# A change to a kernel

A Trainium2 kernel in raw Bass. Each change is traced through the code before it is run; then its result is given, and at the end why.

## The inputs

From the reference program:

~~~python
D_MODEL = 1024
BATCH = 1
SEQ = 512
DEPTH = 1
EPS = 1e-6
NEG_INF = -1e30
FORCE_SCORE = 1e4
N_BRANCH = 3
GMLP_WIDTH = 1024
GMLP_GROUPS = 4
GMLP_GROUP_DIM = GMLP_WIDTH // GMLP_GROUPS
GMLP_CHUNK = 128
NSA_HEADS = 16
NSA_KV_GROUPS = 4
NSA_HEAD_DIM = 64
NSA_HPG = NSA_HEADS // NSA_KV_GROUPS
NSA_Q_WIDTH = NSA_HEADS * NSA_HEAD_DIM
NSA_KV_WIDTH = NSA_KV_GROUPS * NSA_HEAD_DIM
CMP_BLOCK = 32
CMP_STRIDE = 16
CMP_HIDDEN = 256
SEL_BLOCK = 64
SEL_TOP_N = 16
WINDOW = 512
NSA_Q_CHUNK = 64
RNN_WIDTH = 1024
RNN_HEADS = 16
RNN_HEAD_DIM = RNN_WIDTH // RNN_HEADS
CONV_WIDTH = 4
LRU_C = 8.0
D_FF = -(-8 * D_MODEL // (3 * 256)) * 256
IN_SPLITS = (GMLP_WIDTH, GMLP_WIDTH, NSA_Q_WIDTH, 6 * NSA_KV_WIDTH, N_BRANCH * NSA_HEADS, RNN_WIDTH, RNN_WIDTH, N_BRANCH * D_MODEL)
D_IN = sum(IN_SPLITS)
DEPTH_2 = 2
ATT_PATTERNS = ((128, 1), (512, 4), (2048, 16))
N_ATT_GROUPS = 3
ATT_HEADS_PER_GROUP = 4
ATT_HEAD_DIM = 128
ATT_OUT = ATT_HEADS_PER_GROUP * ATT_HEAD_DIM
def setup_inputs(seed=0):
    out = dict(first_inputs(seed))
    for name, value in second_inputs(seed + 1).items():
        if name != "x":
            out[name + "_2"] = value
    return out
def setup_inputs(seed=0):
    import zlib
    import numpy as np
    out = dict(_drawn_inputs(seed))
    spreads = {}
    factors = {'gmlp_ln_g': 2.895,
     'gmlp_ln_b': 3.111,
     'nsa_pe_k': 8.0,
     'rnn_ba': 6.623,
     'rnn_bx': 4.555,
     'norm_w_2': 8.0,
     'b_ada_2': 8.0,
     'ret_gn_w_2': 8.0,
     'final_norm_w_2': 5.71}
    for name, (base, spread) in spreads.items():
        noise = np.random.default_rng([zlib.crc32(name.encode()), seed]).standard_normal(out[name].shape)
        drawn = base * np.exp(spread * noise) if base else spread * noise
        out[name] = __import__('jax').numpy.asarray(drawn.astype(out[name].dtype))
    for name, factor in factors.items():
        out[name] = (out[name] * factor).astype(out[name].dtype)
    return out
~~~

## The kernel

This version passes the check below. Parts that the changes do not touch are left out, as marked.

~~~python
from contextlib import ExitStack
from typing import NamedTuple
import numpy as np
import concourse.bass as bass
from concourse import mybir
ALU = mybir.AluOpType
ACT = mybir.ActivationFunctionType
F32 = mybir.dt.float32
F32R = mybir.dt.float32r
BF16 = mybir.dt.bfloat16
I32 = mybir.dt.int32
AX = mybir.AxisListType.X
P = 128
SEQ = 512
TB = SEQ // P
DM = 1024
KT = DM // P
W = 512
EPS = 1e-6
NEG = -1e30
GROUPS, HPG, DH = 4, 4, 64
CMP_L, CMP_S = 32, 16
NCMP = (SEQ - CMP_L) // CMP_S + 1
# ... lines 24 to 29 left out
AH = 4
NG = 3
RES = 4
RH, RD = 4, 256
# ... lines 34 to 44 left out
ADA_KT = 2
# ... lines 46 to 50 left out
NSA_OWN, LAYER_OWN, ATT_OWN, RET_OWN = 69, TB, 2, 9
# ... lines 52 to 63 left out
def C(**kw):
    return Counts(**kw)
MERGE = [("gate", C(g=1, u0=1, s=4)), ("proj", C(g=1, u1=1))]
STEPS = [
    ("vecs", C(u0=1)),
    ("norm1", C(u0=1, u1=1, h=4, l=4)),
    ("nsa", 2, [("q", C(g=1, u0=1)), ("k", C(g=1, u1=1)), ("v", C(g=1, u0=1)),
                ("att", C(u0=1, u1=1, h=4, l=4))]),
    ("merge_b", 2, MERGE),
    ("gmlp_v", C(g=2, u0=1, u1=1)),
    ("gmlp_w", C(u0=1)),
    ("gmlp_u0", C(g=1, u0=1, u1=1, s=4, l=4)),
    ("gmlp_u1", C(g=1, u0=1, u1=1, s=4, l=4)),
    ("merge_a", 2, MERGE),
    ("rnn_x", C(g=2, u0=1, u1=1)),
    ("rnn_gates0", C(u0=1, u1=1)),
    ("rnn_gates1", C(u0=1, u1=1)),
    ("rnn_g0", C(g=1, u0=1, s=4, l=4)),
    ("rnn_g1", C(g=1, u1=1, s=4, l=4)),
    ("merge_c", 2, MERGE),
    ("w_o", C(g=2, u0=1, u1=1, h=4, l=4)),
    ("norm2", C(u0=1, u1=1, h=4, l=4)),
    ("ffn", 2, [("up", 2, [("a", C(g=1, u0=1, s=2, l=2)), ("b", C(g=1, u1=1, s=2, l=2))]),
                ("down", C(g=2, u0=1, u1=1)), ("ada", C(u0=1))]),
    ("ffn_up0", C(g=1, u0=1, s=2, l=2)),
    ("ffn_up1", C(g=1, u1=1, s=2, l=2)),
    ("ffn_up2", C(g=1, u0=1, s=2, l=2)),
    ("ffn_down", C(g=2, u0=1, u1=1)),
# ... lines 92 to 103 stand in the diff
]
MERGED = {"merge_b": 0, "merge_a": 8, "merge_c": 16, "merge_att": 24, "merge_ret": 32}
MERGED_PER_LAYER = 16
ROWS = {n: TB * k for k, n in enumerate(("norm1", "norm2", "layer", "layer1", "final"))}
ROWS["final"] = ROWS["layer"] + TB * LAYERS
POSTS = {"post1": 0, "post2": TB}
GAINS = {n: k for k, n in enumerate(("norm1", "post1", "norm2", "post2", "final"))}
GAIN_SLOT = {"norm1": 3, "post1": 0, "norm2": 1, "post2": 2, "final": 3}
VARS = {"norm1": 0, "gmlp": TB, "norm2": TB + 1, "layer": 2 * TB + 1}
LAYER_VARS = TB + RH
VARS["final"] = VARS["layer"] + LAYERS * LAYER_VARS
def lay_out(steps, start, prefix, table):
    at = start
    for step in steps:
# ... lines 118 to 120 left out
        else:
            name, turns, body = step
            inner = {}
            end = lay_out(body, at, prefix + name + ".", inner)
            per = end.plus(at, -1)
# ... lines 126 to 131 left out
def at(name, *turns):
    c, strides = TABLE[name]
    for per, turn in zip(strides, turns, strict=True):
        c = c.plus(per, turn)
    return c
class Chain:
    def __init__(self, eng, sem, turn=0, per=0):
        self.eng, self.sem, self.base, self.per, self.n = eng, sem, turn * per, per, 0
    def put(self, ins):
        ins.then_inc(self.sem, 1)
        self.n += 1
    def sync(self):
        self.eng.wait_ge(self.sem, self.base + self.n)
    def link(self, ins):
        self.put(ins)
        self.sync()
    def end(self):
        assert not self.per or self.per == self.n, f"{self.sem}: {self.n} steps, not {self.per}"
def build(nc, a):
    ctx = ExitStack()
    with ctx:
# ... lines 153 to 157 left out
        w_split = sb("w_split", [P, 2, 2, 4, W], F32R)
        h_act = sb("h_act", [P, 2, KT, SEQ], F32R)
        y_act = sb("y_act", [P, 2, KT, SEQ], F32R)
# ... lines 161 to 164 left out
        merged = sb("merged", [P, KT, SEQ])
        R5 = sb("R5", [P, 2304])
        gate_bc = sb("gate_bc", [P, DM])
        cs_tab = sb("cs_tab", [P, 2, SEQ])
        vecs = sb("vecs", [P, V_END])
        cb = sb("cb", [P, B_END], BF16)
# ... lines 171 to 176 stand in the diff
        X1 = xres[:, :, :].rearrange("p a b -> p (a b)")
        w1 = [R0[:, :].rearrange("p (l n) -> p l n", l=16), X1.rearrange("p (l n) -> p l n", l=16)]
        qT = R2[:, 0:2048].rearrange("p (h t) -> p h t", h=HPG)
        kT = R2[:, 2048:3072].rearrange("p (b t) -> p b t", b=2)
        Vt = R2[:, 3072:4096].rearrange("p (t n) -> p t n", t=TB)
        M1 = merged[:, :, :].rearrange("p a b -> p (a b)")
# ... lines 183 to 206 left out
        qa = R0[:, 0:1536].rearrange("p (g t) -> p g t", g=NG)
        ka = R0[:, 1536:3072].rearrange("p (g t) -> p g t", g=NG)
# ... lines 209 to 211 left out
        zs = R2[:, 1536:3584].rearrange("p (h t) -> p h t", h=AH)
        ya = R2[:, 3584:4096]
        rq = R0[:, 0:2048].rearrange("p (a t) -> p a t", a=4)
        Am = R0[:, 2048:4096].rearrange("p (a t) -> p a t", a=4)
        vv = R2[:, 0:1024].rearrange("p (t n) -> p t n", t=TB)
        zt = R2[:, 1024:2048].rearrange("p (t n) -> p t n", t=TB)
        yr = R2[:, 2048:3072].rearrange("p (t n) -> p t n", t=TB)
# ... lines 219 to 221 left out
        st6 = small[:, 8:56]
        mv = small[:, 56:64]
# ... lines 224 to 234 left out
        set_free = [sem("set0_free"), sem("set1_free")]
        ada_in = [sem(f"ada_in{n}") for n in range(ADA_PARTS)]
        x_in = [sem(f"x_in{tb}") for tb in range(TB)]
        (w_hi, w_lo, first_half_done, bank_done, staged, stage_used, hi_made, act_lo, params_in,
         w1_in, vecs_ps, vecs_ready, x_ready, xn_ready, ss_ready, tr_done, gain_in, merged_ready) = [
            sem(n) for n in """w_hi w_lo first_half_done bank_done staged stage_used hi_made act_lo
# ... lines 241 to 257 left out
        (aq_ready, ak_ready, av_ready, za_ready, a_s, a_mx, a_exp, a_fac, a_p, a_t, a_pta, a_ptd,
         a_o) = [sem(n) for n in """aq_ready ak_ready av_ready za_ready a_s a_mx a_exp a_fac a_p a_t
            a_pta a_ptd a_o""".split()]
        (ret_in, rprod, rot_ready, vz_ready, rs_ps, am_ready, ro_ps, yr_dve, yr_mul, yr_ready, rtr_ps,
         out_done) = [sem(n) for n in """ret_in rprod rot_ready vz_ready rs_ps am_ready ro_ps
# ... lines 263 to 270 left out
        v_done = sem("v_done")
# ... lines 272 to 275 left out
        def _(sp):
            weights = a["weights"]
            for half in range(2):
                sp.dma_start(raw[:, half, :, :].rearrange("p t n -> p (t n)"),
                             weights[0, half]).then_inc(raw_in[half], 16)
            with sp.Fori(1, TOTAL.g) as g:
                for half in range(2):
                    sp.wait_ge(w_lo, 2 * g + half - 1)
                    sp.dma_start(raw[:, half, :, :].rearrange("p t n -> p (t n)"),
                                 weights[bass.ds(g, 1), half, :, :].rearrange("a p n -> (a p) n")
                                 ).then_inc(raw_in[half], 16)
            for half in range(2):
                sp.wait_ge(w_lo, 2 * TOTAL.g + half - 1)
                sp.dma_start(raw[:, half, 0, 0:8], weights[0, half, :, 0:8]).then_inc(raw_in[half], 16)
                sp.wait_ge(raw_in[half], 16 * (TOTAL.g + 1))
# ... lines 291 to 295 left out
        def _(pool):
# ... lines 297 to 300 left out
            for name, lo, rows in VEC_ROWS:
                pool.dma_start(stage[lo:lo + rows, 0, 0:P], a[name]).then_inc(params_in, 16)
# ... lines 303 to 337 left out
            pool.wait_ge(act_lo, at("merge_b.gate", 0).l)
            pool.memset(R5[:, 0:2048], 0.0).then_inc(bd_zero, 1)
            pool.wait_ge(bd_zero, 1)
            for n, name in enumerate(("rnn_wa", "rnn_wx")):
                for two in range(2):
                    lo = two * 64
# ... lines 344 to 351 left out
            pool.wait_ge(act_lo, at("merge_c.gate", 0).l)
# ... lines 353 to 356 left out
            def load_ada(panel, part):
                pool.dma_start(ada_w[part].rearrange("p k n -> p (k n)"),
                               a["w_ada"][bass.ds(ADA_PARTS * panel + part, 1), :, :].rearrange("a p n -> (a p) n")
                               ).then_inc(ada_in[part], 16)
# ... lines 361 to 364 left out
            with pool.Fori(0, LAYERS * ADA_PANELS - 1) as panel:
                for part in range(ADA_PARTS):
                    pool.wait_ge(ada_used, ADA_PARTS * panel + part + 1)
                    load_ada(panel + 1, part)
            with pool.Fori(0, LAYERS) as l:
# ... lines 370 to 379 left out
                with pool.Fori(0, RH) as h:
                    it = RH * l + h
                    pool.wait_ge(y_ready, AH * l + AH)
# ... lines 383 to 393 left out
                    pool.wait_ge(vz_ready, 2 * it + 2)
                    for tb in range(TB):
                        pool.wait_ge(yr_dve, TB * it + tb + 1)
                        pool.tensor_tensor(yr[:, tb, :], yr[:, tb, :], gn_bc, ALU.mult).then_inc(yr_mul, 1)
# ... lines 398 to 403 left out
        def _(act):
            def split_hi(g, half):
                act.wait_ge(raw_in[half], 16 * g + 16)
                if not (isinstance(g, int) and g == 0):
                    act.wait_ge(*((first_half_done, g) if half == 0 else (bank_done, 4 * g)))
                act.activation(w_split[:, 0, half, :, :], raw[:, half, :, :], ACT.Copy).then_inc(w_hi, 1)
            def release(s, sem_, value):
                act.wait_ge(sem_, value)
                act.sem_inc(set_free[s], 1)
# ... lines 413 to 427 left out
            def norm_tail(k, rows, before=lambda: None):
                root(k, TB - 1)
                before()
                for tb in range(TB):
                    act.wait_ge(tr_done, rows + tb + 1)
                    act.activation(h_act[:, 0, :, tb * P:(tb + 1) * P],
                                   PS[:, 2 * tb:2 * tb + 2, :].rearrange("p b (k t) -> p (b k) t", t=P),
                                   ACT.Copy).then_inc(hi_made, 1)
# ... lines 436 to 449 left out
            def skip(c):
                split_hi(c.g + 1, 0)
                split_hi(c.g + 1, 1)
            def gate_tiles(c, S, func, n=4, before=4, slot0=0):
                split_hi(c.g + 1, 0)
                act.wait_ge(stage_used, c.s + 4 - before)
                for j in range(n):
                    act.wait_ge(bank_done, 4 * c.g + j + 1)
                    act.activation(stage[:, slot0 + j, :], PS[:, 4 * S + j, :], func).then_inc(staged, 1)
# ... lines 459 to 465 left out
            def merged_hi(c, tiles):
                act.wait_ge(merged_ready, tiles)
                act.wait_ge(bank_done, 4 * c.g)
                for q in range(4):
                    act.activation(h_act[:, 0, 2 * q:2 * q + 2, :], merged[:, 2 * q:2 * q + 2, :],
                                   ACT.Copy).then_inc(hi_made, 1)
# ... lines 472 to 475 left out
            act.activation(vecs[:, :], PS[:, 0, 0:V_END], ACT.Copy).then_inc(vecs_ready, 1)
# ... lines 477 to 481 left out
            act.activation(nc8, c8, ACT.Exp, scale=-1.0).then_inc(lam_exp, 1)
# ... lines 483 to 486 left out
            act.activation(vecs[:, V_C:V_C + KT], vecs[:, V_C:V_C + KT], ACT.Silu).then_inc(cond_ready, 1)
            with act.Fori(0, 2) as gp:
                c = at("nsa.q", gp)
                split_hi(c.g + 1, 0)
                for j in range(4):
                    act.wait_ge(bank_done, 4 * c.g + j + 1)
                    act.activation(qT[:, j, :], PS[:, j, :], ACT.Copy, scale=DH ** -0.5).then_inc(q_ready, 1)
# ... lines 494 to 505 left out
                for j in range(2):
                    act.wait_ge(bank_done, 4 * c.g + 3 + j)
                    act.activation(kT[:, j, :], PS[:, 6 + j, :], ACT.Copy).then_inc(k_ready, 1)
# ... lines 509 to 513 left out
                act.activation(Vt, PS[:, 0:4, 0:256], ACT.Copy).then_inc(v_ready, 1)
# ... lines 515 to 523 left out
                act.activation(R5[0:NCMP, 536:664], PS[0:NCMP, 6, 0:128], ACT.Copy).then_inc(kcvc_ready, 1)
# ... lines 525 to 533 left out
                def o_hi(hp):
                    act.wait_ge(o_ps, 4 * gp + hp + 1)
                    act.activation(y_act[:, 0, bass.ds(4 * gp + hp, 1), :], PS[:, 6:7, :],
                                   ACT.Copy).then_inc(hi_made, 1)
                exps(0)
                exps(1)
                for i in range(ITEMS):
# ... lines 541 to 543 left out
                    if i % 8 == 0:
                        act.wait_ge(pct_ps, 8 * gp + i // 8 + 1)
                        act.activation(PcT[0:NCMP, :], PS[0:NCMP, 7, :], ACT.Copy).then_inc(pct_ready, 1)
                    if b == 0:
                        act.wait_ge(t_ready, ITEMS * gp + i + 1)
                        nk = (qb + 1) * P
                        act.activation(PTn[:, i % 4, 0:nk], PS[:, 4, 0:nk], ACT.Copy).then_inc(pt_act, 1)
# ... lines 551 to 566 left out
            act.activation(wsT, PS[:, 0, :].rearrange("p (g s) -> p g s", g=4), ACT.Copy).then_inc(gw_ready, 1)
# ... lines 568 to 574 left out
            for n in range(2):
                split_hi(c.g + n + 1, 0)
                for j in range(4):
                    act.wait_ge(bank_done, 4 * (c.g + n) + j + 1)
                    act.activation(xrT[:, 4 * n + j, :], PS[:, 4 * n + j, :], ACT.Copy).then_inc(rx_ready, 1)
                release(n, rx_ready, 4 * n + 4)
                split_hi(c.g + n + 1, 1)
            for n in range(2):
# ... lines 583 to 589 left out
                for f in range(4):
                    act.activation(xrT[:, 4 * n + f, :], rT[:, f, :], ACT.Exp,
                                   scale=nc8[:, 4 * n + f:4 * n + f + 1]).then_inc(rg_exp, 1)
                act.wait_ge(rg_exp, 4 * n + 4)
                for f in range(4):
                    act.activation(rT[:, f, :], rT[:, f, :], ACT.Tanh,
                                   scale=c8[:, 4 * n + f:4 * n + f + 1]).then_inc(rg_tanh, 1)
# ... lines 597 to 607 left out
            for tb in range(TB):
                act.wait_ge(bank_done, 4 * c.g + tb + 1)
                act.activation(row0[:, tb, 0:W], PS[:, tb, :], ACT.Copy).then_inc(mo_ready, 1)
# ... lines 611 to 613 left out
            def evac(tb):
                act.wait_ge(bank_done, 4 * (c.g + 1) + tb + 1)
                act.activation(row0[:, tb, W:2 * W], PS[:, 4 + tb, :], ACT.Copy).then_inc(mo_ready, 1)
                act.wait_ge(mo_ready, TB + tb + 1)
                if tb == TB - 1:
                    act.sem_inc(set_free[1], 1)
# ... lines 620 to 622 left out
            def up(c, S):
                gate_tiles(c, S, ACT.Silu, n=2, before=6, slot0=2 * S)
            with act.Fori(0, 2) as ch:
                with act.Fori(0, 2) as i:
# ... lines 627 to 629 left out
                skip(c)
                skip(c.plus(C(g=1)))
# ... lines 632 to 634 left out
            skip(c)
            split_hi(c.g + 2, 0)
            post_head(POSTS["post2"], VARS["layer"], lambda tb: act.wait_ge(fo_ready, tb + 1))
            with act.Fori(0, LAYERS) as l:
                act.wait_ge(mod_ps, 2 * l + 1)
                act.activation(R2[:, 0:2 * DM], PS[:, 0:4, :].rearrange("p a b -> p (a b)"),
                               ACT.Copy).then_inc(mod_ready, 1)
                release(0, mod_ready, 2 * l + 1)
                def gate_rows():
                    act.wait_ge(mod_ps, 2 * l + 2)
                    act.activation(gate_bc[:, :], PS[:, 4:6, :].rearrange("p a b -> p (a b)"),
                                   ACT.Copy).then_inc(mod_ready, 1)
                    release(1, mod_ready, 2 * l + 2)
                norm_tail(VARS["layer"] + LAYER_VARS * l, ROWS["layer"] + TB * l, gate_rows)
                split_hi(at("layer.za", l).g, 1)
                c = at("layer.za", l)
# ... lines 651 to 663 stand in the diff
                            act.wait_ge(bank_done, 4 * c.g + g + 1)
                            act.activation(to[:, g, :].rearrange("p (r i) -> p r i", r=RES),
                                           PS[:, 4 * S + g, :].rearrange("p (i r) -> p r i", r=RES),
                                           ACT.Copy, scale=scale).then_inc(done, 1)
                        release(S, done, NG * it + NG)
                        split_hi(c.g + 1, 1)
# ... lines 670 to 674 left out
                    def pt_evac(r):
                        act.wait_ge(a_t, RES * it + r + 1)
                        act.activation(PTa[r % 2][:, 0:W], PS[:, 4, :], ACT.Copy).then_inc(a_pta, 1)
                    exps(0)
                    exps(1)
                    c = at("layer.head.v", l, h)
                    split_hi(c.g + 1, 0)
                    for r in range(RES):
                        act.wait_ge(bank_done, 4 * c.g + r + 1)
                        act.activation(va[:, :, r, :], PS[:, 4 + r, 0:NG * P].rearrange("p (g n) -> p g n", g=NG),
                                       ACT.Copy).then_inc(av_ready, 1)
                    release(1, av_ready, RES * it + RES)
                    exps(2)
                    exps(3)
                    pt_evac(0)
                    release(0, a_exp, RES * it + RES)
                    for r in range(1, RES):
# ... lines 692 to 714 stand in the diff
                skip(c)
                split_hi(c.g + 2, 0)
                norm_head(VARS["layer"] + LAYER_VARS * (l + 1),
                          lambda tb: act.wait_ge(x_ready, 2 * TB + TB * l + tb + 1))
            split_hi(TOTAL.g, 1)
            root(VARS["final"], TB - 1)
        @block.vector
        def _(dve):
            def split_lo(g, half):
                dve.wait_ge(w_hi, 2 * g + half + 1)
                dve.tensor_tensor(w_split[:, 1, half, :, :], raw[:, half, :, :],
                                  w_split[:, 0, half, :, :].bitcast(F32), ALU.subtract).then_inc(w_lo, 1)
            def skip(c):
                split_lo(c.g + 1, 0)
                split_lo(c.g + 1, 1)
            def low(dst, src, high):
                dve.tensor_tensor(dst, src, high.bitcast(F32), ALU.subtract).then_inc(act_lo, 1)
            def release(s, sem_, value):
                dve.wait_ge(sem_, value)
                dve.sem_inc(set_free[s], 1)
# ... lines 735 to 741 left out
            def norm_tail(own, k, rows, gain, done, c=None):
                def row(tb):
                    dve.wait_ge(dev_ready, k + tb + 1)
                    own.link(dve.reciprocal(rstd[:, tb:tb + 1], rstd[:, tb:tb + 1]))
                    dve.scalar_tensor_tensor(row0[:, tb, :], xres[:, tb, :], rstd[:, tb:tb + 1], gain,
                                             ALU.mult, ALU.mult).then_inc(done, 1)
                def lo(tb):
# ... lines 749 to 780 left out
            def modulation(l):
# ... lines 782 to 784 left out
                dve.tensor_copy(mod_cols[:, :, 2 * KT:], ada[:, bass.ds(l, 1), 2 * KT:]).then_inc(mod_cols_ready, 1)
# ... lines 786 to 788 left out
            def merge(name, sem_own, first, tiles, *turns):
                with dve.Fori(0, 2) as n:
                    own = Chain(dve, sem_own, n if not turns else 2 * turns[0] + n, 0 if first else 4)
# ... lines 792 to 796 left out
                    for j in range(4):
                        dve.wait_ge(bank_done, 4 * c.g + j + 1)
                        dve.wait_ge(staged, c.s - 3 + j)
                        to = merged[:, bass.ds(4 * n + j, 1), :]
# ... lines 801 to 803 left out
                        else:
                            own.link(dve.tensor_tensor(stage[:, j, :], PS[:, 4 + j, :], stage[:, j, :], ALU.mult))
                            dve.tensor_tensor(to, to, stage[:, j:j + 1, :], ALU.add).then_inc(merged_ready, 1)
# ... lines 807 to 858 left out
            with dve.Fori(0, 2) as gp:
# ... lines 860 to 870 left out
                for b in range(2):
                    ins = dve.tensor_tensor(Pc4[:, b], scores[:, b], over(0)[:, b], ALU.subtract)
# ... lines 873 to 901 left out
                def o_lo(hp):
                    dve.wait_ge(hi_made, c.h + hp + 1)
                    to = bass.ds(4 * gp + hp, 1)
# ... lines 905 to 935 left out
            dve.tensor_scalar(rstd, mv[:, 1:8:2], EPS, None, ALU.add).then_inc(var_ready, 1)
# ... lines 937 to 958 left out
            for n in range(2):
                split_lo(c.g + n + 1, 0)
                split_lo(c.g + n + 1, 1)
                for j in range(4):
# ... lines 963 to 968 left out
                    for back in (1, 2, 3):
                        ins = dve.scalar_tensor_tensor(xcT[:, fb, back:], xrT[:, fb, 0:SEQ - back], tap(3 - back),
# ... lines 971 to 989 left out
            for n in range(2):
# ... lines 991 to 997 left out
                dve.wait_ge(act_lo, c.l + 4)
# ... lines 999 to 1022 left out
            def ada_panel(own, layer, panel):
                to = ada_acc[:, bass.ds(panel, 1), :]
                for kt in range(KT):
                    part, k = kt // ADA_KT, kt % ADA_KT
                    if k == 0:
                        dve.wait_ge(ada_in[part], 16 * (ADA_PANELS * layer + panel + 1))
# ... lines 1029 to 1033 left out
            def add_down(c, n, S):
                split_lo(c.g + n + 1, 0)
                for tb in range(TB):
                    dve.wait_ge(bank_done, 4 * (c.g + n) + tb + 1)
                    part = row0[:, tb, n * W:(n + 1) * W]
                    ins = dve.tensor_tensor(part, PS[:, 4 * S + tb, :], part, ALU.add)
                ins.then_inc(set_free[S], 1)
# ... lines 1041 to 1071 left out
            def add(tb):
                dve.wait_ge(bank_done, 4 * (c.g + 1) + tb + 1)
                part = row0[:, tb, W:2 * W]
                dve.tensor_tensor(part, PS[:, tb, :], part, ALU.add).then_inc(fo_ready, 1)
                dve.wait_ge(fo_ready, tb + 1)
                if tb == TB - 1:
                    dve.sem_inc(set_free[0], 1)
            post_head(own, POSTS["post2"], ROWS["layer"], gains[:, GAIN_SLOT["post2"], :], add)
            with dve.Fori(0, LAYERS) as l:
# ... lines 1081 to 1087 left out
                with dve.Fori(0, AH) as h:
# ... lines 1089 to 1108 left out
                    split_lo(at("layer.head.v", l, h).g + 1, 0)
# ... lines 1110 to 1116 left out
                    split_lo(at("layer.head.v", l, h).g + 1, 1)
                    dve.wait_ge(a_o, it + 1)
                    dve.wait_ge(za_ready, 4 * l + 4)
                    own.link(dve.tensor_tensor(
                        ya.rearrange("p (i r) -> p i r", r=RES),
                        PS[:, 6, :].rearrange("p (r i) -> p i r", r=RES),
                        zs[:, bass.ds(h, 1), :].rearrange("p a (i r) -> p (a i) r", r=RES), ALU.mult))
                    own_split(own, lambda part: y_act[:, part, bass.ds(h, 1), :], ya.unsqueeze(1))
                    release(1, act_lo, c.l + 1)
# ... lines 1126 to 1134 stand in the diff
                    cos, sin = cs_tab[:, 0, :], cs_tab[:, 1, :]
                    for b in range(2):
                        dve.wait_ge(bank_done, 4 * c.g + 2 * b + 2)
                        if b:
                            dve.wait_ge(rot_ready, 4 * it + 2)
                        for k, (bank, tab) in enumerate(((0, cos), (1, sin), (1, cos), (0, sin))):
                            dve.tensor_tensor(Am[:, k, :], PS[:, 2 * b + bank, :], tab, ALU.mult
# ... lines 1142 to 1147 stand in the diff
                        n = SEQ - j * P
                        dve.tensor_tensor(Am[:, j, 0:n], PS[:, j, 0:n], dec[:, 0:n], ALU.mult
                                          ).then_inc(am_ready, 1)
# ... lines 1151 to 1157 stand in the diff
                        own.put(dve.bn_aggr(mv[:, 2 * tb:2 * tb + 2], st6[:, 6 * tb:6 * tb + 6]))
                    own.sync()
# ... lines 1160 to 1176 stand in the diff
                merged_lo(c)
                dve.wait_ge(mod_ready, 2 * l + 2)
                modulation(l + 1)
                for n in range(2):
                    split_lo(c.g + n + 1, 0)
                    for tb in range(TB):
# ... lines 1183 to 1185 left out
                        ins = dve.tensor_tensor(xres[:, tb, n * W:(n + 1) * W], xres[:, tb, n * W:(n + 1) * W],
# ... lines 1187 to 1191 left out
                    dve.sem_inc(set_free[n], 1)
                    if n == 0:
                        split_lo(c.g + 1, 1)
                own.end()
            split_lo(TOTAL.g, 1)
            own = Chain(dve, own_norm)
# ... lines 1198 to 1200 left out
        def _(pe):
            def mm(out, lhsT, rhs, start, stop):
                return pe.matmul(out, lhsT, rhs, start=start, stop=stop, skip_group_check=True)
            def group(c, S, tile, feat=True, n=4, width=W, kph=(4, 4), wait=True, bank0=0):
                if wait:
                    pe.wait_ge(set_free[S], (c.u0, c.u1)[S])
                total = sum(kph)
                passes = ((0, 0), (0, 1), (1, 0)) if feat else ((0, 0), (1, 0), (0, 1))
                for half in range(2):
                    pe.wait_ge(w_lo, 2 * c.g + half + 1)
                    ks = range(kph[half])
                    order = [(k, j) for k in ks for j in range(n)] if half == 0 else \
                        [(k, j) for j in range(n) for k in ks]
                    for k, j in order:
                        kt = half * kph[0] + k
                        for x, (wp, ap) in enumerate(passes):
                            first, final = kt == 0 and x == 0, kt == total - 1 and x == 2
                            out = PS[:, 4 * S + bank0 + j, 0:width]
                            if feat:
                                last = mm(out, tile.w(w_split[:, wp, half, k, :], j), tile.a(ap, kt, j), first, final)
                            else:
                                last = mm(out, tile.a(ap, kt, j), w_split[:, wp, half, k, 0:width], first, final)
                        if half == 1 and k == kph[1] - 1:
# ... lines 1224 to 1241 stand in the diff
                def __init__(self, buf):
                    self.buf = buf
                def a(self, part, kt, j):
                    return self.buf[:, part, kt, :]
                def w(self, row, j):
                    return row[:, j * P:(j + 1) * P]
            class rows_of:
                def __init__(self, buf, pick):
                    self.buf, self.pick = buf, pick
                def a(self, part, kt, j):
                    return self.pick(self.buf[:, part, kt, :], j)
            def block_rows(x, j):
                return x[:, j * P:(j + 1) * P]
            H, Y = feat_of(h_act), feat_of(y_act)
            Hr = rows_of(h_act, block_rows)
            def norm_transposes(c, rows):
                for tb in range(TB):
                    if tb % 2 == 0:
                        pe.wait_ge(set_free[tb // 2], (c.u0, c.u1)[tb // 2])
                    pe.wait_ge(xn_ready, rows + tb + 1)
                    for kt in range(KT):
                        last = pe.transpose(PS[:, 2 * tb + kt // 4, kt % 4 * P:(kt % 4 + 1) * P],
                                            row0[:, tb, kt * P:(kt + 1) * P], ident)
                    last.then_inc(tr_done, 1)
            def merge(name, *turns, kph=(4, 4)):
                with pe.Fori(0, 2) as n:
                    group(at(name + ".gate", *turns, n), 0, H)
                    c = at(name + ".proj", *turns, n)
                    pe.wait_ge(act_lo, c.l)
                    group(c, 1, Y, kph=kph)
# ... lines 1272 to 1275 left out
            pe.wait_ge(act_lo, at("nsa.q", 0).l)
            pe.wait_ge(w1_in, 64)
            with pe.Fori(0, 2) as gp:
# ... lines 1279 to 1282 left out
                pe.wait_ge(set_free[0], c.u0)
                pe.wait_ge(set_free[1], c.u1)
# ... lines 1285 to 1302 left out
                for g in range(2):
                    mm(PS[:, 6 + g, 0:16 * NCMP], ident_b,
                       cmask.unsqueeze(2).to_broadcast([P, TB, HPG, NCMP]), True, False)
                    for qb in range(TB):
                        for hp in range(HPG):
                            lo = (HPG * qb + hp) * NCMP
# ... lines 1309 to 1321 left out
                def transposed(i):
                    pe.wait_ge(pt_dve if i % 2 else pt_act, ITEMS // 2 * gp + i // 2 + 1)
                def transposes(i):
                    pe.wait_ge(p_ready, ITEMS * gp + i + 1)
                    if i >= 2:
                        transposed(i - 2)
                    for kb in range(item(i)[2] + 1):
                        last = pe.transpose(PS[:, 4 + i % 2, kb * P:(kb + 1) * P],
                                            Pn[:, i % 4, kb * P:(kb + 1) * P], ident)
                    last.then_inc(t_ready, 1)
# ... lines 1332 to 1340 left out
                def values(i):
                    hp, g, qb, b = item(i)
                    o = PS[64 * g:64 * g + 64, 6, :]
                    if i % 8 == 0:
                        if g == 0 and hp:
                            pe.wait_ge(act_lo, c.l + hp)
# ... lines 1347 to 1370 left out
            pe.wait_ge(set_free[0], at("gmlp_w").u0)
# ... lines 1372 to 1374 left out
            for n in range(2):
                c = at(f"gmlp_u{n}")
                group(c, 0, H)
                pe.wait_ge(set_free[1], c.u1)
# ... lines 1379 to 1391 left out
            for n in range(2):
                c = at(f"rnn_gates{n}")
                for i in range(2):
                    pe.wait_ge(set_free[i], (c.u0, c.u1)[i])
                    for f in range(4):
                        fb = 4 * n + f
                        pe.wait_ge(xc_ready, fb + 1)
                        mm(PS[:, 4 * i + f, :], bd[:, i, fb, :], xcT[:, fb, :], True, True).then_inc(rg_ps, 1)
# ... lines 1400 to 1403 left out
            pe.wait_ge(act_lo, c.l + 4)
# ... lines 1405 to 1408 left out
            pe.wait_ge(act_lo, c.l + TB)
            Yr = rows_of(y_act, block_rows)
            with pe.Fori(0, 2) as ch:
                with pe.Fori(0, 2) as i:
                    group(at("ffn.up.a", ch, i), 0, H)
                    group(at("ffn.up.b", ch, i), 1, H)
                c = at("ffn.down", ch)
                pe.wait_ge(act_lo, c.l)
                for n in range(2):
                    group(c.plus(C(g=n)), n, Yr, feat=False)
                pe.wait_ge(set_free[0], at("ffn.ada", ch).u0)
                pe.wait_ge(ada_summed, ch + 1)
                for col in range(ADA_COLS):
                    last = mm(PS[:, 0, col:col + 1], ada_acc[:, col // 4, col % 4 * P:(col % 4 + 1) * P],
                              cf[:, C_ONE:C_ONE + 1], True, True)
                last.then_inc(ada_ps, 1)
            for n in range(3):
                group(at(f"ffn_up{n}"), n % 2, H)
            c = at("ffn_down")
            pe.wait_ge(act_lo, c.l)
            for n in range(2):
                group(c.plus(C(g=n)), 1 - n, Yr, feat=False, kph=(4, 2))
            residues = rows_of(h_act, lambda x, j: x[:, j:SEQ:RES])
            with pe.Fori(0, LAYERS) as l:
                c = at("layer.mod", l)
                pe.wait_ge(mod_cols_ready, l + 1)
                for S, u, banks in ((0, c.u0, range(4)), (1, c.u1, range(4, 6))):
                    pe.wait_ge(set_free[S], u)
                    for bank in banks:
                        for j in range(4):
                            col = mod_cols[:, 0, 4 * bank + j:4 * bank + j + 1]
                            last = mm(PS[:, bank, j * P:(j + 1) * P], col.to_broadcast([P, P]), ident, True, True)
                    last.then_inc(mod_ps, 1)
# ... lines 1442 to 1452 stand in the diff
                        if r >= 2:
                            pe.wait_ge(a_exp, RES * it + r - 1)
                        b0 = 2 * (r % 2)
                        d1 = B_D1 + (RES - 1 - r) * P
                        mm(PS[:, b0, :], qa[:, 0, r * P:(r + 1) * P], ka[:, 0, :], True, False)
                        mm(PS[:, b0, :], ident_b, cb[:, d1:d1 + W], False, True)
                        mm(PS[:, b0 + 1, 0:256], ident_b, cb[:, B_D2:B_D2 + 256], True, False)
                        for g in (1, 2):
                            last = mm(PS[:, b0 + 1, (g - 1) * P:g * P], qa[:, g, r * P:(r + 1) * P],
                                      ka[:, g, r * P:(r + 1) * P], False, True)
                        last.then_inc(a_s, 1)
                    def transposes(r):
                        pe.wait_ge(a_p, RES * it + r + 1)
                        if r:
                            pe.wait_ge(a_pta, RES * it + r)
                            pe.wait_ge(a_ptd, RES * it + r)
                        for kb in range(6):
                            last = pe.transpose(PS[:, 4 + kb // 4, kb % 4 * P:(kb % 4 + 1) * P],
                                                Pa[r][:, kb * P:(kb + 1) * P], ident)
                        last.then_inc(a_t, 1)
                    def values(r):
                        pe.wait_ge(a_pta, RES * it + r + 1)
                        pe.wait_ge(a_ptd, RES * it + r + 1)
                        for kb in range(6):
                            v = va[:, 0, kb, :] if kb < 4 else va[:, kb - 3, r, :]
                            last = mm(PS[:, 6, r * P:(r + 1) * P], v, PTa[r % 2][:, kb * P:(kb + 1) * P],
# ... lines 1479 to 1484 stand in the diff
                    scores(2)
                    scores(3)
                    pe.wait_ge(set_free[1], c.u1)
                    for r in range(RES):
                        transposes(r)
                        if r:
# ... lines 1491 to 1502 stand in the diff
                        for x in range(2):
# ... lines 1504 to 1524 stand in the diff
                for n in range(2):
                    group(c.plus(C(g=n)), n, Hr, feat=False)
def panels(inp):
    out = np.zeros((TOTAL.g, 2, P, 4, W), np.float32)
    def put(g, w, cols, k0=0, kts=KT):
        n = 0
        for half, k in enumerate((4, kts - 4) if kts > 4 else (2, 2)):
            to = 0
            for lo, width in cols:
                rows = w[(k0 + n) * P:(k0 + n + k) * P, lo:lo + width]
                out[g, half, :, 0:k, to:to + width] = rows.reshape(k, P, width).transpose(1, 0, 2)
                to += width
            n += k
    w_in, kv = inp["w_in"][0], IN_OFF["kv"]
    for gp in range(2):
        put(at("nsa.q", gp).g, w_in, [(IN_OFF["q"] + gp * W + (g * HPG + j) * DH, DH)
                                      for j in range(HPG) for g in range(2)])
        put(at("nsa.k", gp).g, w_in, [(kv + b * 256 + gp * P, P) for b in (0, 1, 2, 4)])
        put(at("nsa.v", gp).g, w_in, [(kv + b * 256 + gp * P, P) for b in (3, 5)]
            + [(IN_OFF["nsag"] + gp * 24, 24)])
    w_b = inp["w_br_b"][0].reshape(2, 2, HPG, DH, DM).transpose(0, 2, 1, 3, 4).reshape(DM, DM)
    for name, n_gate, w in (("merge_b", 1, w_b), ("merge_a", 0, inp["w_br_a"][0]),
                            ("merge_c", 2, inp["w_br_c"][0])):
        for n in range(2):
            put(at(name + ".gate", n).g, w_in, [(IN_OFF["mg"] + n_gate * DM + n * W, W)])
            put(at(name + ".proj", n).g, w, [(n * W, W)])
    for n in range(2):
        put(at("gmlp_v").g + n, w_in, [(IN_OFF["v"] + n * W, W)])
        put(at(f"gmlp_u{n}").g, w_in, [(IN_OFF["u"] + n * W, W)])
        put(at("rnn_x").g + n, w_in, [(IN_OFF["xr"] + n * W, W)])
        put(at(f"rnn_g{n}").g, w_in, [(IN_OFF["rg"] + n * W, W)])
# ... lines 1556 to 1584 left out
def constants():
# ... lines 1586 to 1595 left out
    end = np.arange(NCMP) * CMP_S + CMP_L - 1
# ... lines 1597 to 1645 left out
~~~

## The check

Each version is built for the chip and then run in the instruction-level simulator with its race detector on. The run must end, and the outputs must be finite and agree with the reference within bounds. A version can fail by a data race, a semaphore race, a deadlock, NaN or inf, wrong values, a read of memory that it has not written, or a refusal by the build. The simulator fills memory that was never written with NaN and refuses most reads of bytes that still belong to an earlier tile.

## Change 1, to the kernel above

~~~diff
--- before.py
+++ after.py
@@ -92,12 +92,12 @@
     ("layer", LAYERS, [
         ("mod", C(u0=1, u1=1)),
         ("norm", C(u0=1, u1=1, h=4, l=4)),
-        ("za", C(g=1, u0=1)),
-        ("head", AH, [("q", C(g=1, u1=1)), ("k", C(g=1, u0=1)), ("v", C(g=1, u1=1)),
+        ("za", C(g=1, u1=1)),
+        ("head", AH, [("q", C(g=1, u0=1)), ("k", C(g=1, u1=1)), ("v", C(g=1, u1=1)),
                       ("att", C(u0=1, u1=1, l=1))]),
         ("merge_att", 2, MERGE),
         ("ret", RH, [("qk", C(g=1, u0=1)), ("vz", C(g=1, u1=1)), ("scores", C(u0=1)),
-                     ("out", C(u1=1)), ("z", C(u0=1)), ("tr", C(u1=1, h=2, l=2))]),
+                     ("tr", C(h=2, l=2))]),
         ("merge_ret", 2, MERGE),
         ("w_out", C(g=2, u0=1, u1=1, h=4, l=4)),
     ]),
@@ -171,6 +171,8 @@
         cf = sb("cf", [P, C_END])
         small = sb("small", [P, 96])
         PS = ctx.enter_context(nc.psum_tensor("PS", [P, 8, W], F32))
+        def two_banks(bank):
+            return PS[:, bank:bank + 2, :].rearrange("p b (a n) -> p (b a) n", n=RD)
         ident = cf[:, C_ID:C_ID + P]
         ident_b = cb[:, B_ID:B_ID + P]
         mT = merged
@@ -651,13 +653,13 @@
                 split_hi(c.g + 1, 0)
                 for j in range(4):
                     act.wait_ge(bank_done, 4 * c.g + j + 1)
-                    act.activation(zs[:, j, :], PS[:, j, :], ACT.Silu).then_inc(za_ready, 1)
-                release(0, za_ready, 4 * l + 4)
+                    act.activation(zs[:, j, :], PS[:, 4 + j, :], ACT.Silu).then_inc(za_ready, 1)
+                release(1, za_ready, 4 * l + 4)
                 split_hi(c.g + 1, 1)
                 with act.Fori(0, AH) as h:
                     it = AH * l + h
-                    for name, S, to, done, scale in (("q", 1, qa, aq_ready, 128 ** -0.5),
-                                                     ("k", 0, ka, ak_ready, 1.0)):
+                    for name, S, to, done, scale in (("q", 0, qa, aq_ready, 128 ** -0.5),
+                                                     ("k", 1, ka, ak_ready, 1.0)):
                         c = at("layer.head." + name, l, h)
                         split_hi(c.g + 1, 0)
                         for g in range(NG):
@@ -692,23 +694,30 @@
                         pt_evac(r)
                     split_hi(c.g + 1, 1)
                 merge("layer.merge_att", l)
-                with act.Fori(0, RH) as h:
+                def head(h):
                     it = RH * l + h
-                    skip(at("layer.ret.qk", l, h))
                     c = at("layer.ret.vz", l, h)
                     act.wait_ge(v_done, it + 1)
-                    act.activation(vv, PS[:, 4:8, 0:RD], ACT.Copy).then_inc(vz_ready, 1)
-                    release(1, vz_ready, 2 * it + 1)
+                    act.activation(vv, two_banks(4), ACT.Copy).then_inc(vz_ready, 1)
                     deviation(VARS["layer"] + LAYER_VARS * l + TB + h)
                     split_hi(c.g + 1, 0)
                     act.wait_ge(bank_done, 4 * c.g + 4)
-                    act.activation(zt, PS[:, 0:4, RD:2 * RD], ACT.Silu).then_inc(vz_ready, 1)
-                    release(0, vz_ready, 2 * it + 2)
+                    act.activation(zt, two_banks(4), ACT.Silu).then_inc(vz_ready, 1)
+                    release(1, vz_ready, 2 * it + 2)
                     split_hi(c.g + 1, 1)
+                def transposed(h):
+                    it = RH * l + h
                     for b in range(2):
                         act.wait_ge(rtr_ps, 2 * it + b + 1)
-                        act.activation(y_act[:, 0, bass.ds(2 * h + b, 1), :], PS[:, 4 + b:5 + b, :],
+                        act.activation(y_act[:, 0, bass.ds(2 * h + b, 1), :], PS[:, 6 + b:7 + b, :],
                                        ACT.Copy).then_inc(hi_made, 1)
+                skip(at("layer.ret.qk", l, 0))
+                with act.Fori(0, RH - 1) as h:
+                    head(h)
+                    skip(at("layer.ret.qk", l, h + 1))
+                    transposed(h)
+                head(RH - 1)
+                transposed(RH - 1)
                 merge("layer.merge_ret", l)
                 c = at("layer.w_out", l)
                 merged_hi(c, 24 + 16 * l + 16)
@@ -1126,9 +1135,8 @@
                     dve.sem_inc(y_ready, 1)
                     own.end()
                 merge("layer.merge_att", own_lmerge, True, MERGED["merge_att"] + 16 * l, l)
-                with dve.Fori(0, RH) as h:
+                def query_key(h):
                     it = RH * l + h
-                    own = Chain(dve, own_ret, it, RET_OWN)
                     c = at("layer.ret.qk", l, h)
                     split_lo(c.g + 1, 0)
                     dve.wait_ge(cs_ready, 2)
@@ -1142,6 +1150,9 @@
                                               ).then_inc(rprod, 1)
                     release(0, rprod, 8 * it + 8)
                     split_lo(c.g + 1, 1)
+                def head(h):
+                    it = RH * l + h
+                    own = Chain(dve, own_ret, it, RET_OWN)
                     dve.wait_ge(ret_in, 32 * it + 32)
                     for j in range(TB):
                         dve.wait_ge(rs_ps, TB * it + j + 1)
@@ -1151,7 +1162,7 @@
                     release(0, am_ready, TB * it + TB)
                     for tb in range(TB):
                         dve.wait_ge(ro_ps, TB * it + tb + 1)
-                        own.put(dve.bn_stats(st6[:, 6 * tb:6 * tb + 6], PS[:, 4 + tb, 0:RD]))
+                        own.put(dve.bn_stats(st6[:, 6 * tb:6 * tb + 6], PS[:, 6 + tb // 2, tb % 2 * RD:(tb % 2 + 1) * RD]))
                     own.sync()
                     dve.sem_inc(stats_done, 1)
                     for tb in range(TB):
@@ -1160,17 +1171,23 @@
                     dve.tensor_scalar(rstd, mv[:, 1:8:2], EPS, None, ALU.add).then_inc(var_ready, 1)
                     invert(own, VARS["layer"] + LAYER_VARS * l + TB + h)
                     for tb in range(TB):
-                        dve.tensor_scalar(yr[:, tb, :], PS[:, 4 + tb, 0:RD], mv[:, 2 * tb:2 * tb + 1],
+                        dve.tensor_scalar(yr[:, tb, :], PS[:, 6 + tb // 2, tb % 2 * RD:(tb % 2 + 1) * RD], mv[:, 2 * tb:2 * tb + 1],
                                           rstd[:, tb:tb + 1], ALU.subtract, ALU.mult).then_inc(yr_dve, 1)
-                    release(1, yr_dve, TB * it + TB)
                     skip(at("layer.ret.vz", l, h))
+                    own.end()
+                def transposed(h):
                     c = at("layer.ret.tr", l, h)
                     for b in range(2):
                         to = bass.ds(2 * h + b, 1)
                         dve.wait_ge(hi_made, c.h + b + 1)
-                        low(y_act[:, 1, to, :], PS[:, 4 + b:5 + b, :], y_act[:, 0, to, :])
-                    release(1, act_lo, c.l + 2)
-                    own.end()
+                        low(y_act[:, 1, to, :], PS[:, 6 + b:7 + b, :], y_act[:, 0, to, :])
+                query_key(0)
+                with dve.Fori(0, RH - 1) as h:
+                    head(h)
+                    query_key(h + 1)
+                    transposed(h)
+                head(RH - 1)
+                transposed(RH - 1)
                 merge("layer.merge_ret", own_merge_l2, False, MERGED["merge_ret"] + 16 * l, l)
                 c = at("layer.w_out", l)
                 own = Chain(dve, own_wout, l, 8)
@@ -1224,18 +1241,18 @@
                             last.then_inc(bank_done, 1 if j < n - 1 else 5 - n)
                     if half == 0:
                         last.then_inc(first_half_done, 1)
-            def token_part(c, S, tile, lo, width, signal):
+            def token_part(c, bank, tile, part):
                 for half in range(2):
                     pe.wait_ge(w_lo, 2 * c.g + half + 1)
                     for k, j in [(k, j) for k in range(4) for j in range(TB)] if half == 0 else \
                             [(k, j) for j in range(TB) for k in range(4)]:
                         for x, (wp, ap) in enumerate(((0, 0), (1, 0), (0, 1))):
-                            last = mm(PS[:, 4 * S + j, lo:lo + width], tile.a(ap, 4 * half + k, j),
-                                      w_split[:, wp, half, k, lo:lo + width],
+                            last = mm(PS[:, bank + j // 2, j % 2 * RD:(j % 2 + 1) * RD], tile.a(ap, 4 * half + k, j),
+                                      w_split[:, wp, half, k, part * RD:(part + 1) * RD],
                                       half + k + x == 0, half == 1 and k == 3 and x == 2)
-                        if signal and half == 1 and k == 3:
+                        if part and half == 1 and k == 3:
                             last.then_inc(bank_done, 1)
-                    if signal and half == 0:
+                    if part and half == 0:
                         last.then_inc(first_half_done, 1)
                 return last
             class feat_of:
@@ -1442,11 +1459,11 @@
                 c = at("layer.norm", l)
                 norm_transposes(c, ROWS["layer"] + TB * l)
                 pe.wait_ge(act_lo, c.l + TB)
-                group(at("layer.za", l), 0, H)
+                group(at("layer.za", l), 1, H)
                 with pe.Fori(0, AH) as h:
                     it = AH * l + h
-                    group(at("layer.head.q", l, h), 1, H, n=NG)
-                    group(at("layer.head.k", l, h), 0, H, n=NG)
+                    group(at("layer.head.q", l, h), 0, H, n=NG)
+                    group(at("layer.head.k", l, h), 1, H, n=NG)
                     c = at("layer.head.att", l, h)
                     pe.wait_ge(set_free[0], c.u0)
                     def scores(r):
@@ -1479,6 +1496,7 @@
                                       kb == 0, kb == 5)
                         if r == RES - 1:
                             last.then_inc(a_o, 1)
+                    pe.wait_ge(ak_ready, NG * it + NG)
                     scores(0)
                     scores(1)
                     group(at("layer.head.v", l, h), 1, residues, feat=False, width=NG * P)
@@ -1491,12 +1509,11 @@
                             values(r - 1)
                     values(RES - 1)
                 merge("layer.merge_att", l, kph=(2, 2))
-                with pe.Fori(0, RH) as h:
+                def head(h):
                     it = RH * l + h
-                    group(at("layer.ret.qk", l, h), 0, H)
                     c = at("layer.ret.vz", l, h)
                     pe.wait_ge(set_free[1], c.u1)
-                    token_part(c, 1, Hr, 0, RD, False).then_inc(v_done, 1)
+                    token_part(c, 4, Hr, 0).then_inc(v_done, 1)
                     pe.wait_ge(rot_ready, 4 * it + 4)
                     pe.wait_ge(set_free[0], at("layer.ret.scores", l, h).u0)
                     for j in range(TB):
@@ -1504,21 +1521,29 @@
                             last = mm(PS[:, j, 0:SEQ - j * P], rq[:, 2 + x, j * P:(j + 1) * P],
                                       rq[:, x, j * P:SEQ], x == 0, x == 1)
                         last.then_inc(rs_ps, 1)
-                    pe.wait_ge(set_free[1], at("layer.ret.out", l, h).u1)
+                    pe.wait_ge(vz_ready, 2 * it + 1)
+                    pe.wait_ge(act_lo, at("layer.ret.tr", l, h).l)
                     for tb in range(TB):
                         pe.wait_ge(am_ready, TB * it + tb + 1)
                         for j in range(tb + 1):
-                            last = mm(PS[:, 4 + tb, 0:RD], Am[:, j, (tb - j) * P:(tb - j + 1) * P], vv[:, j, :],
-                                      j == 0, j == tb)
+                            last = mm(PS[:, 6 + tb // 2, tb % 2 * RD:(tb % 2 + 1) * RD],
+                                      Am[:, j, (tb - j) * P:(tb - j + 1) * P], vv[:, j, :], j == 0, j == tb)
                         last.then_inc(ro_ps, 1)
-                    pe.wait_ge(set_free[0], at("layer.ret.z", l, h).u0)
-                    token_part(at("layer.ret.vz", l, h), 0, Hr, RD, RD, True)
-                    pe.wait_ge(set_free[1], at("layer.ret.tr", l, h).u1)
+                    token_part(c, 4, Hr, 1)
+                def transposes(h):
+                    it = RH * l + h
                     pe.wait_ge(yr_ready, TB * it + TB)
                     for b in range(2):
                         for tb in range(TB):
-                            last = pe.transpose(PS[:, 4 + b, tb * P:(tb + 1) * P], yr[:, tb, b * P:(b + 1) * P], ident)
+                            last = pe.transpose(PS[:, 6 + b, tb * P:(tb + 1) * P], yr[:, tb, b * P:(b + 1) * P], ident)
                         last.then_inc(rtr_ps, 1)
+                group(at("layer.ret.qk", l, 0), 0, H)
+                with pe.Fori(0, RH - 1) as h:
+                    head(h)
+                    group(at("layer.ret.qk", l, h + 1), 0, H)
+                    transposes(h)
+                head(RH - 1)
+                transposes(RH - 1)
                 merge("layer.merge_ret", l)
                 c = at("layer.w_out", l)
                 pe.wait_ge(act_lo, c.l + 4)
~~~

### Trace

1. Hunks in order.
 - STEPS: `za` moves from u0 to u1. `q` becomes u0 and `k` becomes u1. In `ret`, `out` and `z` go, and `tr` keeps only h=2, l=2.
 - `two_banks(bank)`: a view of two PSUM banks as four 256-column blocks.
 - ACT: `zs` reads banks 4-7 and releases set 1. q and k swap sets. `vv` and `zt` read banks 4-5, and the transposed results come from banks 6-7. The head loop is skewed (`head(h)`, `skip`, `transposed(h)`).
 - DVE: `query_key`, `head` and `transposed` are split and skewed. Statistics and `yr` read banks 6-7, two blocks per bank, and two releases of set 1 go.
 - PE: `token_part` packs two token blocks per bank. za, q and k swap sets, and a wait on `ak_ready` is added. Retention outputs and transposes go to banks 6-7, under waits on `vz_ready` and `act_lo`. The loop is skewed.

2. Set counts. Per retention head, set 0 is used by `qk` and `scores` (u0=2) and released by `release(0, rprod, 8 * it + 8)` and `release(0, am_ready, TB * it + TB)`: two. Set 1 has u1=1 from `vz` and one `release(1, vz_ready, 2 * it + 2)`. In the attention head, q and att give u0=2 against the releases on `aq_ready` and `a_exp`. k, v and att give u1=3 against `ak_ready`, `av_ready` and `act_lo`. All agree.

3. Does the q/k swap let PE read `ka` too early? `set_free[0]` now follows q alone. The new `pe.wait_ge(ak_ready, NG * it + NG)` stands before `scores(0)`: it=0 needs 3, it=5 needs 18, it=15 (were there that many) needs 48. `qa` is covered by `set_free[0]`, which ACT releases on `aq_ready`. Closed.

4. Do banks 6-7 survive without a set? `out` waits on `act_lo` at `tr`.l, which is base+0 for h=0, base+2 for h=1 and base+6 for h=3. `low` raises `act_lo` after reading the bank, and DVE got there through `hi_made`, after ACT's read. Transposes of head h overwrite banks that `yr_dve` has finished reading, since Pool multiplies `yr` only after `pool.wait_ge(yr_dve, ...)` and PE waits on `yr_ready`. Pool's increments of `yr_ready` are in left-out lines. On leaving, `merge` waits `pe.wait_ge(act_lo, c.l)` before `group(c, 1, Y, ...)`. Ordered.

5. Could the skew hang or overwrite live data? PE order for h=0: part 0, scores, out, part 1, qk(1), transposes(0). DVE order: am products, statistics, `yr`, `skip(vz 0)`, `query_key(1)`, `transposed(0)`. qk(1) needs `set_free[0]` from `am_ready`, which comes earlier, and `w_lo` from the skip, which needs ACT's splits, which need part 1's signals. `query_key(1)` writes `Am` after DVE waited on `ro_ps` 4, so PE's reads are over. `yr` of head 1 is written after `hi_made` of head 0. `zt` of head 1 is written after ACT waited on `rtr_ps`, behind Pool's read. The tail `head(3)`, `transposed(3)` has no qk left to split. RET_OWN is 9: four `bn_stats`, four `bn_aggr`, and one link in `invert` if its left-out body has one. No cycle shows in the printed lines.

6. Shapes: `two_banks(4)` is [128, 4, 256], and so are `vv` and `zt`. Block j sits at bank 4 + j//2, column j%2·256, matching PE's output. Closed.

7. Do the packed groups in `token_part` keep their sums? The first-half order is `[(k, j) for k in range(4) for j in range(TB)]`, with start set at `half + k + x == 0`. By hand for bank 4 in part 0:
 - k=0, j=0: x=0 starts and writes columns 0-255; x=1 and x=2 add.
 - k=0, j=1: x=0 also starts, now on columns 256-511 of the same bank 4.
 - k=1, j=0: start is False on columns 0-255.
 The Trainium skill (PSUM page) states that a starting matmul clears the written bits of the whole 2 KiB bank in the quadrants it writes, not only its own columns, and that a later non-starting matmul overwrites where the bit is clear. So k=1, x=0 for j=0 replaces the k=0 sum. After that the bits are set and k=1..7 accumulate.

8. Test for rescue: could the second half or another start restore it? Half 1 is j-major, but `half + k + x` is then at least 1, so no start occurs and nothing is recomputed. j=3 does the same to j=2 in bank 5. Before the change each j had its own bank, `4 * S + j`, so no start touched another sum. Token blocks 0 and 2 now lose the first 128 of 1024 contraction rows, in V (part 0) and again in z (part 1), for every head of every layer. Blocks 1 and 3 stay whole. The bits are clear for certain on every schedule, because PE matmuls complete in program order. The values are finite.

9. Do the other packed writes fail likewise? In `out`, tb=0 completes its group (j==tb) before tb=1 starts in bank 6, and tb=2 completes before tb=3 in bank 7. Clearing the bits of a finished sum leaves its data. The transposes do not accumulate.

10. Is there a bank conflict in the statistics? DVE waits `ro_ps` at `TB * it + tb + 1` and reads bank 6 columns 0-255 for tb=0. PE needs only `am_ready` 2 to write tb=1 into bank 6. Nothing orders that write against this read; the same holds for tb=2 against tb=3 in bank 7. The bytes are disjoint, but the Trainium skill's PSUM page says a TensorE write and a VectorE read in one bank and quadrant at the same time collide even on disjoint columns. Whether they coincide depends on timing: DVE reaches the read only after all four `am_ready` products, while PE can start tb=1 after the second. This is a real hazard, but a possible one. The ACT reads wait for everything (`v_done`, `bank_done` 4·g+4).

11. Weighing. The lost k=0 partial sums in `token_part` are certain on every schedule, and they come earlier in the program than the bank overlap. The bank overlap in `bn_stats` ranks second and could be reported as a conflict if the two accesses coincide. Counts, skew and buffer reuse hold. The forecast is finite but wrong outputs, from an eighth of the contraction missing in V and in the gate for half the token blocks.

Verdict before the run: it gives wrong values (chance of passing: 5 in 100).

### Result

The version failed with a data race.

~~~text
PsumBankConflict: PSUM bank conflict (core 0): DVE READ(PS) and the earlier PE WRITE(PS) both use PSUM bank 6, partitions 0-31, and nothing orders them: the earlier instruction is PE instruction #7496 and engine DVE is only synchronized with PE instructions through #7494.
Prior Instruction I-11123 :  PE Matmult out=[dt.float32@PS_set+3328:[[4096, 128], [1, 256]]] in=[dt.float32@R2_set+256:[[4096, 128], [1, 256]], dt.float32@R0_set+2560:[[4096, 128], [1, 128]]] start_tensor_calc=False stop_tensor_calc=True tile_size=(128, 128) tile_position=(0, 0)  update:S[ro_ps]++1
Current Instruction I-5295 : DVE BNStats wait:S[ro_ps]>=R[DVE_tmp_5276] out=[dt.float32@small_set+8:[[96, 128], [1, 6]]] in=[dt.float32@PS_set+3072:[[4096, 128], [1, 256]]]  update:S[dve_ret]++1
~~~

## Trying a fix

Step 10 found it: DVE's `bn_stats` for block 0 reads bank 6 at 3072, synchronized through PE #7494, while #7496 writes block 1 at 3328. The wait must cover both blocks. Step 7's start, silent in this message, must come once per bank in `token_part`.

~~~diff
--- before.py
+++ after.py
@@ -1162,5 +1162,5 @@
                     release(0, am_ready, TB * it + TB)
                     for tb in range(TB):
-                        dve.wait_ge(ro_ps, TB * it + tb + 1)
+                        dve.wait_ge(ro_ps, TB * it + tb // 2 * 2 + 2)
                         own.put(dve.bn_stats(st6[:, 6 * tb:6 * tb + 6], PS[:, 6 + tb // 2, tb % 2 * RD:(tb % 2 + 1) * RD]))
                     own.sync()
@@ -1250,5 +1250,5 @@
                             last = mm(PS[:, bank + j // 2, j % 2 * RD:(j % 2 + 1) * RD], tile.a(ap, 4 * half + k, j),
                                       w_split[:, wp, half, k, part * RD:(part + 1) * RD],
-                                      half + k + x == 0, half == 1 and k == 3 and x == 2)
+                                      half + k + x + j % 2 == 0, half == 1 and k == 3 and x == 2)
                         if part and half == 1 and k == 3:
                             last.then_inc(bank_done, 1)
~~~

The waits become 2, 2, 4, 4 above `TB * it`, so PE has left each bank before DVE reads it; PE's later blocks wait only on `am_ready`, already raised, so no cycle forms. In `token_part`, blocks 1 and 3 find bits cleared by blocks 0 and 2 and overwrite first, then add. No count changes. The remaining risk is a hidden ordering fault in Pool's left-out lines under the skew. Chance of passing: 83 in 100.

The patched version passed the check.

The pass confirms the two edits together; neither was tested alone, and the patched version was not run on a chip. The raised wait, one more for blocks 0 and 2, cures the bank conflict. It gives up the overlap of block 0's statistics with block 1's matmuls, and of block 2's with block 3's, which sharing a bank does not allow. The packing, the set changes and the skew stay. Pool's increments of `yr_ready`, which let PE overwrite banks 6-7 with the transposes, stand in left-out lines, so that order rests on the pass alone.

## Why change 1 failed

One rule of the Trainium skill's PSUM page decides the reported failure; a second one decides the values, which the run did not come to compare. A TensorE write and a VectorE read in one bank and quadrant at once collide even on disjoint columns, with an error and mostly wrong data read; on trn2 the run would end with that error, and the statistics could be wrong, whenever the two coincide. A starting matmul clears the written bits of its whole bank in the quadrants it writes. Before the change each block had its own bank, `PS[:, 4 + tb, 0:RD]` and `4 * S + j`.

The trace in hindsight. Step 10 found the exact pair, but called it "a real hazard, but a possible one", and step 11 ranked it second. Step 11 assumed that the two accesses must coincide in time to be reported. The check states that the race detector is on, and the order is missing on every schedule. Step 11 also ranked the lost sums first because they come earlier in the program; finite wrong numbers stop nothing until outputs are compared, so the conflict is met first.

Steps 7 and 8 still hold by the second rule. The patched version does not have their fault: with `half + k + x + j % 2 == 0` only blocks 0 and 2 start, once per bank in each part. The wrong values alone were not run.

To carry over. When a change packs several blocks into one PSUM bank, check that each access by another engine is ordered, before or after, against every matmul that writes that bank and quadrant, and rank an unordered pair ahead of wrong values when a race detector is on. Check as well that, of the accumulation groups interleaved in one bank and quadrant, only the first matmul issued there sets the start flag.
